# Query-block pair order (0, 3, 1, 2) inside the fused stick-breaking and forgetting attention pipeline

A Trainium2 kernel in raw Bass, reviewed for correctness before it was run.

## The reference

~~~python
import jax, jax.numpy as jnp
from jax import lax
import numpy as np
D_MODEL = 1024
BATCH = 1
SEQ = 1024
DEPTH = 1
CHUNK = 64
Q_BLOCK = 128
HEAD_DIM = 64
N_SB_HEADS = 8
N_FOX_HEADS = 8
SB_WIDTH = N_SB_HEADS * HEAD_DIM
FOX_WIDTH = N_FOX_HEADS * HEAD_DIM
N_BRANCHES = 2
D_FF = 2816
CONV_WIDTH = 3
EPS = 1e-6
OFF_SB = 0
OFF_FOX = OFF_SB + 3 * SB_WIDTH
OFF_FORGET = OFF_FOX + 3 * FOX_WIDTH
OFF_GATE = OFF_FORGET + N_FOX_HEADS
IN_COLS = OFF_GATE + N_BRANCHES * D_MODEL
kernel_name = "hybrid_stickbreak_fox_convffn"
def rms_norm(x, g):
    xf = x.astype(jnp.float32)
    y = xf * lax.rsqrt(jnp.mean(xf * xf, axis=-1, keepdims=True) + EPS)
    return y.astype(x.dtype) * g
def split_heads(t, n_heads):
    b, s, _ = t.shape
    return t.reshape(b, s, n_heads, HEAD_DIM).transpose(0, 2, 1, 3)
def merge_heads(t):
    b, h, s, d = t.shape
    return t.transpose(0, 2, 1, 3).reshape(b, s, h * d)
def stick_breaking_attention(q, k, v):
    seq = q.shape[2]
    scale = HEAD_DIM ** -0.5
    outs = []
    for start in range(0, seq, Q_BLOCK):
        end = start + Q_BLOCK
        qb = q[:, :, start:end]
        kp, vp = k[:, :, :end], v[:, :, :end]
        z = jnp.einsum("bhqd,bhkd->bhqk", qb, kp).astype(jnp.float32) * scale
        q_pos = start + jnp.arange(Q_BLOCK)[:, None]
        k_pos = jnp.arange(end)[None, :]
        strict = k_pos < q_pos
        log_fail = jnp.where(strict, jax.nn.log_sigmoid(-z), 0.0)
        after = lax.cumsum(log_fail, axis=3, reverse=True) - log_fail
        w = jnp.where(strict, jnp.exp(jax.nn.log_sigmoid(z) + after), 0.0)
        outs.append(jnp.einsum("bhqk,bhkd->bhqd", w.astype(v.dtype), vp))
    return jnp.concatenate(outs, axis=2)
def forgetting_attention(q, k, v, log_f):
    seq = q.shape[2]
    scale = HEAD_DIM ** -0.5
    c = lax.cumsum(log_f, axis=2)
    outs = []
    for start in range(0, seq, Q_BLOCK):
        end = start + Q_BLOCK
        qb = q[:, :, start:end]
        kp, vp = k[:, :, :end], v[:, :, :end]
        z = jnp.einsum("bhqd,bhkd->bhqk", qb, kp).astype(jnp.float32) * scale
        z = z + c[:, :, start:end, None] - c[:, :, None, :end]
        q_pos = start + jnp.arange(Q_BLOCK)[:, None]
        k_pos = jnp.arange(end)[None, :]
        z = jnp.where(k_pos <= q_pos, z, -jnp.inf)
        p = jax.nn.softmax(z, axis=-1)
        outs.append(jnp.einsum("bhqk,bhkd->bhqd", p.astype(v.dtype), vp))
    return jnp.concatenate(outs, axis=2)
def causal_depthwise_conv(u, w, b):
    c = u.shape[-1]
    y = lax.conv_general_dilated(
        u, w.astype(u.dtype)[:, None, :],
        window_strides=(1,), padding=[(CONV_WIDTH - 1, 0)],
        dimension_numbers=("NWC", "WIO", "NWC"), feature_group_count=c)
    return y + b
def setup_inputs(seed: int = 0) -> dict:
    key = jax.random.key(seed)
    ks = jax.random.split(key, 16)
    nrm = lambda k, shape, fan_in: jax.random.normal(k, shape, jnp.float32) * fan_in ** -0.5
    gain = lambda k, shape: 1.0 + 0.1 * jax.random.normal(k, shape, jnp.float32)
    return {
        "x": jax.random.normal(ks[0], (BATCH, SEQ, D_MODEL), jnp.float32),
        "g_mix": gain(ks[1], (DEPTH, D_MODEL)),
        "w_in": nrm(ks[2], (DEPTH, D_MODEL, IN_COLS), D_MODEL),
        "b_forget": jax.random.uniform(ks[3], (DEPTH, N_FOX_HEADS), jnp.float32, 1.0, 5.0),
        "b_gate": 0.01 * jax.random.normal(ks[4], (DEPTH, N_BRANCHES * D_MODEL), jnp.float32),
        "g_q": gain(ks[5], (DEPTH, HEAD_DIM)),
        "g_k": gain(ks[6], (DEPTH, HEAD_DIM)),
        "w_o_sb": nrm(ks[7], (DEPTH, SB_WIDTH, D_MODEL), SB_WIDTH),
        "w_o_fox": nrm(ks[8], (DEPTH, FOX_WIDTH, D_MODEL), FOX_WIDTH),
        "w_out": nrm(ks[9], (DEPTH, D_MODEL, D_MODEL), D_MODEL),
        "g_ffn": gain(ks[10], (DEPTH, D_MODEL)),
        "w_up": nrm(ks[11], (DEPTH, D_MODEL, 2 * D_FF), D_MODEL),
        "conv_w": nrm(ks[12], (DEPTH, CONV_WIDTH, 2 * D_FF), CONV_WIDTH),
        "conv_b": 0.01 * jax.random.normal(ks[13], (DEPTH, 2 * D_FF), jnp.float32),
        "w_down": nrm(ks[14], (DEPTH, D_FF, D_MODEL), D_FF),
    }
def reference(x, g_mix, w_in, b_forget, b_gate, g_q, g_k, w_o_sb, w_o_fox, w_out,
              g_ffn, w_up, conv_w, conv_b, w_down):
    b, s, _ = x.shape
    for layer in range(DEPTH):
        h = rms_norm(x, g_mix[layer])
        proj = h @ w_in[layer]
        q_sb = split_heads(proj[..., OFF_SB:OFF_SB + SB_WIDTH], N_SB_HEADS)
        k_sb = split_heads(proj[..., OFF_SB + SB_WIDTH:OFF_SB + 2 * SB_WIDTH], N_SB_HEADS)
        v_sb = split_heads(proj[..., OFF_SB + 2 * SB_WIDTH:OFF_FOX], N_SB_HEADS)
        q_fx = split_heads(proj[..., OFF_FOX:OFF_FOX + FOX_WIDTH], N_FOX_HEADS)
        k_fx = split_heads(proj[..., OFF_FOX + FOX_WIDTH:OFF_FOX + 2 * FOX_WIDTH], N_FOX_HEADS)
        v_fx = split_heads(proj[..., OFF_FOX + 2 * FOX_WIDTH:OFF_FORGET], N_FOX_HEADS)
        q_fx = rms_norm(q_fx, g_q[layer])
        k_fx = rms_norm(k_fx, g_k[layer])
        f_logit = (proj[..., OFF_FORGET:OFF_GATE] + b_forget[layer]).astype(jnp.float32)
        log_f = jax.nn.log_sigmoid(f_logit).transpose(0, 2, 1)
        gates = jax.nn.sigmoid(proj[..., OFF_GATE:] + b_gate[layer]).reshape(b, s, N_BRANCHES, D_MODEL)
        y_sb = merge_heads(stick_breaking_attention(q_sb, k_sb, v_sb)) @ w_o_sb[layer]
        y_fx = merge_heads(forgetting_attention(q_fx, k_fx, v_fx, log_f)) @ w_o_fox[layer]
        mixed = gates[:, :, 0] * y_sb + gates[:, :, 1] * y_fx
        x = x + mixed @ w_out[layer]
        h = rms_norm(x, g_ffn[layer])
        u = causal_depthwise_conv(h @ w_up[layer], conv_w[layer], conv_b[layer])
        gate, val = u[..., :D_FF], u[..., D_FF:]
        x = x + (jax.nn.silu(gate) * val) @ w_down[layer]
    return x
_drawn_inputs = setup_inputs
def setup_inputs(seed=0):
    import zlib
    import numpy as np
    out = dict(_drawn_inputs(seed))
    spreads = {}
    factors = {'b_gate': 25.936, 'g_q': 3.476, 'g_k': 3.37, 'conv_b': 8.0}
    for name, (base, spread) in spreads.items():
        noise = np.random.default_rng([zlib.crc32(name.encode()), seed]).standard_normal(out[name].shape)
        drawn = base * np.exp(spread * noise) if base else spread * noise
        out[name] = __import__('jax').numpy.asarray(drawn.astype(out[name].dtype))
    for name, factor in factors.items():
        out[name] = (out[name] * factor).astype(out[name].dtype)
    return out
~~~

## The kernel before

This version passed the check below.

Parts that the change does not touch are left out, as marked.

~~~python
from contextlib import ExitStack
import concourse.bass as bass
from concourse import mybir
F32 = mybir.dt.float32
F32R = mybir.dt.float32r
ALU = mybir.AluOpType
ACT = mybir.ActivationFunctionType
P = 128
S = 1024
D = 1024
H = 8
HD = 64
FF = 2816
EPS = 1e-6
NEG = -1e30
KT = D // P
TB = S // P
HALF = 512
FT = FF // P
PAIRS = H // 2
OFF_FOX = 3 * H * HD
OFF_FORGET = 2 * OFF_FOX
OFF_GATE = OFF_FORGET + H
SB, FX = 0, 1
def after(eng, sem, value):
    if isinstance(value, int) and value <= 0:
        return
    eng.wait_ge(sem, value)
BLOCKS = 4 * TB
SLOTS = BLOCKS + 4
CHUNK_MMS = 3 * KT
CHUNKS = [dict(target=(FX, SB)[k // 6], c=k % 6, start=3 * k, slots=3 if k < 11 else 2) for k in range(12)]
def block_of(n):
    return n // TB, n % TB, (n // TB) % 2, n // (2 * TB)
def chunk_at(n):
    for k in CHUNKS:
        if 0 <= n - k["start"] < k["slots"]:
            per = CHUNK_MMS // k["slots"]
            return k["target"], k["c"], per * (n - k["start"]), per * (n - k["start"] + 1)
    return None
def copied_at(n):
    for k in CHUNKS:
        if n == k["start"] + k["slots"]:
            return k["target"], k["c"]
    return None
def make_schedule(last):
    groups, aux, e, g = [[] for _ in range(SLOTS)], [None] * SLOTS, 0, 0
    for n in range(SLOTS):
        k = n - n % 2
        if k >= 4:
            q = (k - 4) // 2
            p = q % (TB // 2)
            mine = range(p + 1)
            split = (p + 2) // 2
            for j in (mine[:split] if n % 2 == 0 else mine[split:]):
                groups[n].append(dict(e=e, g=g, q=q, p=p, j=j, unit=(2 * q) // TB))
                e, g = e + 1, g + 1
        done = copied_at(n)
        if done and (done[1] >= 4 or done[0] == FX) and not (last and done[0] == SB):
            aux[n] = dict(e=e, c=done[1], target=done[0])
            e += 1
    return groups, aux, e, g
SCHEDULES = {last: make_schedule(last) for last in (False, True)}
EVENTS, NGROUPS = SCHEDULES[False][2:]
assert EVENTS % 2 == 0 and NGROUPS % 2 == 0
PRO_EVENTS = 2
def v_event(aux, target, c):
    return next(a["e"] for a in aux if a and a["target"] == target and a["c"] == c)
def last_event_of_pair(groups, q):
    return max(g["e"] for gs in groups for g in gs if g["q"] == q)
def last_group_of_pair(groups, q):
    return max(g["g"] for gs in groups for g in gs if g["q"] == q)
def build(nc, x, g_mix, w_in, b_forget, b_gate, g_q, g_k, w_o_sb, w_o_fox, w_out, g_ffn, w_up,
          conv_w, conv_b, w_down, out):
    o_dram = nc.dram_tensor("attn_out_t", (2 * PAIRS * P, S), F32, kind="Internal").ap()
    cum_dram = nc.dram_tensor("neg_cum_forget", (H, S), F32, kind="Internal").ap()
    x2_dram = nc.dram_tensor("mid_residual", (S, D), F32, kind="Internal").ap()
    win_v = w_in[0].rearrange("(k p) n -> p k n", p=P)
    wup_v = w_up[0].rearrange("(k p) n -> p k n", p=P)
    wosb_v = w_o_sb[0].rearrange("(k p) n -> p k n", p=P)
    wofx_v = w_o_fox[0].rearrange("(k p) n -> p k n", p=P)
    with ExitStack() as whole:
        def maker(ctx):
            def sb(name, shape, dt=F32):
                return ctx.enter_context(nc.sbuf_tensor(name, shape, dt))
            def ps(name, shape=(P, S)):
                return ctx.enter_context(nc.psum_tensor(name, list(shape), F32))
            def sem(name):
                return ctx.enter_context(nc.semaphore(name))
            return sb, ps, sem
        sb, _, _ = maker(whole)
        ident = sb("ident", [P, P])
        head_ones = sb("head_ones", [P, P])
        mask_f = sb("mask_f", [P, 2, P])
        maskr = sb("maskr", [P, 2, P], F32R)
        identr = sb("identr", [P, P], F32R)
        zero = sb("zero", [P, 1])
        zero3 = zero[:].rearrange("p (a b) -> p a b", a=1).to_broadcast([P, KT, P])
        cols = sb("cols", [P, 5, FT * 2])
        gqk = sb("gqk", [P, 4])
        bfc = sb("bfc", [H, 1])
        early = whole.enter_context(ExitStack())
        sbh, _, _ = maker(early)
        hTh = sbh("hTh", [P, KT, S], F32R)
        hTl = sbh("hTl", [P, KT, S], F32R)
        with ExitStack() as ctx:
            sb, ps, sem = maker(ctx)
            gain = sb("gain", [P, D])
            rows = sb("rows", [2 * FT, 5, P])
            xt = [sb(f"xt{j}", [P, D]) for j in range(2)]
            xn = [sb(f"xn{j}", [P, D]) for j in range(2)]
            stat = sb("stat", [P, 3, 2])
            turned = [ps(f"turned{j}") for j in range(2)]
            turned_c = ps("turned_c", (P, 512))
            gain_in, consts_in, small_in = sem("gain_in"), sem("consts_in"), sem("small_in")
            x_in = [sem(f"x_in{j}") for j in range(2)]
# ... lines 117 to 234 left out
        with ExitStack() as ctx:
# ... lines 236 to 275 left out
            def ordinal(i, target, c):
                return 8 + 12 * i + c + (6 if target == SB else 0)
            def qk_ordinal(i, target, c):
                return 4 + 8 * i + c + (4 if target == SB else 0)
            @block.sync
            def _(sp):
                def load(w, slot, col):
                    after(sp, w_low, w - 1)
                    sp.dma_start(raw[slot][:], win_v[:, :, bass.ds(col, P)]).then_inc(raw_in[slot], 16)
                def double_k(br, f):
                    sp.wait_ge(qk_low, f + 1)
                    sp.wait_ge(qk_high, f + 1)
                    for t in (kh, kl):
                        sp.dma_start(t[br][0][HD:P, :].bitcast(F32), t[br][0][0:HD, :].bitcast(F32)).then_inc(k_doubled[br], 16)
                        sp.dma_start(t[br][1][0:HD, :].bitcast(F32), t[br][1][HD:P, :].bitcast(F32)).then_inc(k_doubled[br], 16)
                def store(i, br):
                    sp.wait_ge(o_done, 16 * i + 8 * (br + 1))
                    sp.dma_start(o_dram[bass.ds((i + PAIRS * br) * P, P), :], ost[:]).then_inc(o_stored, 16)
                load(0, 0, OFF_FORGET)
                load(1, 1, 0)
# ... lines 296 to 329 left out
                    after(pool, proj_done, 2 * w - 2)
                    pool.tensor_tensor(wh[slot][:], raw[slot][:], zero3, ALU.add).then_inc(w_high, 1)
                    pool.wait_ge(w_high, w + 1)
                    pool.tensor_tensor(wl[slot][:], raw[slot][:], wh[slot][:].bitcast(F32), ALU.subtract).then_inc(w_low, 1)
                for w in range(4):
                    split(w, w // 2, w % 2)
                with pool.Fori(0, PAIRS - 1) as i:
                    for c in range(6):
                        split(4 + 6 * i + c, 2 + 3 * i + c // 2, c % 2)
                for c in range(3):
                    i = PAIRS - 1
                    split(4 + 6 * i + c, 2 + 3 * i + c // 2, c % 2)
            @block.tensor
            def _(pe):
                def multiply(k, slot, w, c, lo, hi):
                    if lo == 0:
                        pe.wait_ge(w_low, w + 1)
                        after(pe, staged, k)
                    t = slice(HALF * (c % 2), HALF * (c % 2) + HALF)
                    for n in range(lo, hi):
                        kt, kind = n // 3, n % 3
                        stat_ = wl if kind == 2 else wh
                        mov = hTl if kind == 1 else hTh
                        mm = pe.matmul(proj[:], stat_[slot][:, kt, :], mov[:, kt, t], start=(n == 0), stop=(n == CHUNK_MMS - 1))
                    if hi == CHUNK_MMS:
                        mm.then_inc(proj_done, 1)
                def turn_free(e, i):
                    after(pe, turned_h, PRO_EVENTS + EVENTS * i + max(e - 1, 0))
                    after(pe, turned_l, PRO_EVENTS + EVENTS * i + max(e - 1, 0))
                def turn_v(k, e):
                    pe.wait_ge(staged, k + 1)
                    for j in range(4):
                        mm = pe.transpose(turn_ps[e % 2][:, j * P:(j + 1) * P], stage[:, j * P:(j + 1) * P], ident[:])
                    mm.then_inc(turned, 1)
                for w in range(4):
                    for c in range(2):
                        k = 2 * w + c
                        multiply(k, w % 2, w, c, 0, CHUNK_MMS)
                        if w == 3:
                            turn_v(k, c)
                def iteration(i, last):
                    groups, aux = SCHEDULES[last][:2]
                    pending = None
                    def weigh(g):
                        slot, h, br = g["g"] % 2, g["unit"] % 2, g["unit"] // 2
                        pe.wait_ge(turned_h, PRO_EVENTS + EVENTS * i + g["e"] + 1)
                        pe.wait_ge(turned_l, PRO_EVENTS + EVENTS * i + g["e"] + 1)
                        if g["j"] == 0:
                            after(pe, o_done, 16 * i + g["q"])
                        diag = g["j"] == g["p"]
                        for kb in range(2):
                            for pt in (pth, ptl):
                                first = g["j"] == 0 and kb == 0 and pt is pth
                                final = diag and kb == 1 and pt is ptl
                                if diag and kb == 1:
                                    mm = pe.matmul(pv[:, P:2 * P], v[br][:, 2 * g["j"] + kb, h, :],
                                                   pt[slot][:, 2 * P:3 * P], start=False, stop=final)
                                else:
                                    mm = pe.matmul(pv[:, 0:2 * P], v[br][:, 2 * g["j"] + kb, h, :],
                                                   pt[slot][:, 2 * P * kb:2 * P * kb + 2 * P], start=first, stop=False)
                        mm.then_inc(pv_done, 1)
                    def score(n):
                        if n < BLOCKS:
                            unit, b, h, br = block_of(n)
                            if b == 0 and h == 0:
                                if br == SB:
                                    pe.wait_ge(qk_low, 8 * i + 4)
                                    pe.wait_ge(qk_high, 8 * i + 4)
                                else:
                                    pe.wait_ge(qk_low, qk_ordinal(i, FX, 3) + 1)
                                    pe.wait_ge(qk_high, qk_ordinal(i, FX, 3) + 1)
                                pe.wait_ge(k_doubled[br], 64 * i + 64)
                            after(pe, score_used, BLOCKS * i + max(n - 1, 0))
                            width = P * (b + 1)
                            for c0 in range(0, width, HALF):
                                c1 = min(c0 + HALF, width)
                                o = scores[n % 2]
                                q_t = qs[br][h][:, b * P:(b + 1) * P]
                                pe.matmul(o[:, c0:c1], q_t, kh[br][h][:, c0:c1], start=True, stop=False)
                                mm = pe.matmul(o[:, c0:c1], q_t, kl[br][h][:, c0:c1], start=False, stop=(c1 < width))
                            mm = pe.matmul(o[:, width - P:width], identr[:], maskr[:, br, :], start=False, stop=True)
                            mm.then_inc(scored, 1)
                    def project(chunk, part, parts):
                        if chunk:
                            target, c, lo, hi = chunk
                            tile = (0 if target == FX else 3) + c // 2
                            cut = [lo + (hi - lo) * p // parts for p in (part, part + 1)]
                            multiply(ordinal(i, target, c), tile % 2, 4 + 6 * i + tile, c, *cut)
                    for n in range(SLOTS):
                        chunk = chunk_at(n)
                        if last and chunk and chunk[0] == SB:
                            chunk = None
                        for g in groups[n]:
                            blk = 2 * g["q"] + 1
                            if blk < 2 * TB:
                                pe.wait_ge(sb_w, 16 * i + blk + 1)
                            else:
                                pe.wait_ge(fx_w, 16 * i + blk - 15)
                            turn_free(g["e"], i)
                            o, col = turn_ps[g["e"] % 2], 0
                            for kb in (2 * g["j"], 2 * g["j"] + 1):
                                for b in (2 * g["p"], 2 * g["p"] + 1):
                                    if kb <= b:
                                        mm = pe.transpose(o[:, col:col + P], prob[b][:, kb * P:(kb + 1) * P], ident[:])
                                        col += P
                            mm.then_inc(turned, 1)
                            if pending is not None:
                                weigh(pending)
                            pending = g
                            if g is groups[n][0]:
                                score(n)
                            project(chunk, groups[n].index(g), len(groups[n]))
                        if not groups[n]:
                            score(n)
                            project(chunk, 0, 1)
                        a = aux[n]
                        if a:
                            turn_free(a["e"], i)
                            if a["c"] >= 4:
                                turn_v(ordinal(i, a["target"], a["c"]), a["e"])
                            else:
                                pe.wait_ge(squared, 4 * i + a["c"] + 1)
                                pe.matmul(turn_ps[a["e"] % 2][:], head_ones[:], sqt[:], start=True, stop=True).then_inc(turned, 1)
                    weigh(pending)
                with pe.Fori(0, PAIRS - 1) as i:
                    iteration(i, False)
                iteration(PAIRS - 1, True)
            @block.scalar
            def _(act):
# ... lines 459 to 490 left out
                for c in range(6):
                    k = 2 + c
                    stage_copy(k, c, HD ** -0.5 if c < 2 else 1.0, c if c else 0, 1 if c == 5 else 0)
                    act.wait_ge(staged, k + 1)
                    if c < 4:
                        split_high(SB, c, c)
                    else:
                        act.wait_ge(turned, c - 4 + 1)
                        v_high(SB, c, c - 4)
                def iteration(i, last):
                    groups, aux = SCHEDULES[last][:2]
                    e0 = PRO_EVENTS + EVENTS * i
                    def group_high(g):
                        w = (4 if g["j"] < g["p"] else 3) * P
                        act.wait_ge(turned, e0 + g["e"] + 1)
                        after(act, pv_done, NGROUPS * i + max(g["g"] - 1, 0))
                        act.activation(pth[g["g"] % 2][:, 0:w], turn_ps[g["e"] % 2][:, 0:w], ACT.Copy).then_inc(turned_h, 1)
                    for n in range(SLOTS + 1):
                        gs = groups[n] if n < SLOTS else []
                        copied = copied_at(n)
                        if copied and not (last and copied[0] == SB):
                            target, c = copied
                            k = ordinal(i, target, c)
                            e_before = 0
                            if c == 5:
                                e_before = e0 + v_event(aux, target, 4) + 1
                            elif c == 0:
                                if target == FX:
                                    e_before = e0
                                else:
                                    e_before = e0 + v_event(aux, FX, 5) + 1
                            stage_copy(k, c, HD ** -0.5 if (target == SB and c < 2) else 1.0,
                                       qk_ordinal(i, target, min(c, 4)), e_before)
                        if n >= 6 and n % 2 == 0:
                            q = (n - 6) // 2
                            h = (2 * q // TB) % 2
                            act.wait_ge(pv_done, NGROUPS * i + last_group_of_pair(groups, q) + 1)
                            after(act, o_done, 16 * i + max(q - 1, 0))
                            src, dst = (slice(HD, P), slice(0, HD)) if h == 0 else (slice(0, HD), slice(HD, P))
                            act.activation(otmp[q % 2][dst, :], pv[src, 0:2 * P], ACT.Copy).then_inc(half_out, 1)
                        if copied and copied[0] == FX and copied[1] < 4:
                            act.wait_ge(staged, ordinal(i, *copied) + 1)
                            act.activation(sqt[:], stage[:], ACT.Square).then_inc(squared, 1)
                        fin = copied_at(n - 1) if n else None
                        if fin and last and fin[0] == SB:
                            fin = None
                        fin_e = aux[n - 1]["e"] if fin and aux[n - 1] else None
                        if fin and fin[0] == FX and fin[1] < 4:
                            act.wait_ge(turned, e0 + fin_e + 1)
                            act.activation(sqt[:], turn_ps[fin_e % 2][:], ACT.Ln, scale=1.0 / HD, bias=eps_t[:, 0:1]).then_inc(turned_h, 1)
                            act.wait_ge(turned_h, e0 + fin_e + 1)
                            act.activation(sqt[:], sqt[:], ACT.Exp, scale=-0.5).then_inc(inv_rms, 1)
                        if fin and fin[1] >= 4:
                            act.wait_ge(turned, e0 + fin_e + 1)
                            after(act, pv_done, NGROUPS * i + (0 if fin[0] == FX else NGROUPS // 2))
                            v_high(fin[0], fin[1], fin_e)
                        if n < BLOCKS:
                            unit, b, h, br = block_of(n)
                        if gs:
                            group_high(gs[0])
                        if n < 2 * TB:
                            pr, s = prob[b], scores[n % 2]
                            act.wait_ge(scored, BLOCKS * i + n + 1)
                            after(act, turned, e0 + (last_event_of_pair(groups, n // 2 - 4) + 1 if n >= TB else 0))
                            if n == 5:
                                act.wait_ge(cum_stored, 16)
                            act.activation(pr[:], s[:, 0:P * (b + 1)], ACT.Abs).then_inc(absd, 1)
                            act.wait_ge(absd, 16 * i + n + 1)
                            act.activation(pr[:], pr[:], ACT.Exp, scale=-1.0).then_inc(expd, 1)
                            for g in gs[1:]:
                                group_high(g)
                            act.wait_ge(expd, 16 * i + n + 1)
                            act.activation(pr[:], pr[:], ACT.Ln, bias=1.0).then_inc(lned, 1)
                        else:
                            for g in gs[1:]:
                                group_high(g)
                        if 1 <= n <= 2 * TB:
                            pb = prob[(n - 1) % TB]
                            act.wait_ge(score_used, BLOCKS * i + n)
                            act.activation(pb[:], pb[:], ACT.Exp).then_inc(sb_w, 1)
                        if 2 * TB <= n < BLOCKS:
                            act.wait_ge(score_used, BLOCKS * i + n + 1)
                            act.activation(prob[b][:], prob[b][:], ACT.Exp, scale=-1.0, bias=row_max[:, n:n + 1],
                                           accum_out=den[:, n:n + 1]).then_inc(fx_exp, 1)
                        if fin:
                            target, c = fin
                            if c < 4:
                                if c == 0:
                                    after(act, scored, BLOCKS * i + (0 if target == FX else 16))
                                if target == FX:
                                    act.wait_ge(turned_l, e0 + fin_e + 1)
                                else:
                                    act.wait_ge(staged, ordinal(i, target, c) + 1)
                                split_high(target, c, qk_ordinal(i, target, c))
                with act.Fori(0, PAIRS - 1) as i:
                    iteration(i, False)
                iteration(PAIRS - 1, True)
            @block.vector
            def _(dve):
                dve.memset(eps_t[:], EPS).then_inc(eps_set, 1)
                def split_low(target, c):
                    t = slice(HALF * (c % 2), HALF * (c % 2) + HALF)
                    hi = qs[target] if c < 2 else kh[target]
                    lo = qs[target] if c < 2 else kl[target]
                    a, b = slice(0, HD), slice(HD, P)
                    dve.tensor_tensor(lo[0][b if c < 2 else a, t], stage[a, :], hi[0][a, t].bitcast(F32), ALU.subtract)
                    dve.tensor_tensor(lo[1][a if c < 2 else b, t], stage[b, :], hi[1][b, t].bitcast(F32), ALU.subtract).then_inc(qk_low, 1)
                def v_low(target, c, e):
                    t = slice(4 * (c % 2), 4 * (c % 2) + 4)
                    for h in range(2):
                        d = dve.tensor_tensor(v[target][:, t, h, HD:P],
                                              turn_ps[e % 2][:].rearrange("p (t h c) -> p t h c", h=2, c=HD)[:, :, h, :],
                                              v[target][:, t, h, 0:HD].bitcast(F32), ALU.subtract)
                    d.then_inc(turned_l, 1)
                for c in range(2):
                    xg = prob[6][0:H, 0:HALF] if c == 0 else prob[5][0:H, 0:HALF]
                    dve.wait_ge(fg, 2)
                    dve.tensor_scalar(xg, xg, 0.0, None, ALU.min).then_inc(fgd, 1)
                dve.wait_ge(fg, 4)
                dve.wait_ge(fgd, 2)
                dve.tensor_tensor_scan(prob[7][0:H, 0:HALF], prob[7][0:H, 0:HALF], prob[6][0:H, 0:HALF], 0.0, ALU.add, ALU.subtract).then_inc(fgd, 1)
                dve.wait_ge(fgd, 3)
                dve.tensor_tensor_scan(prob[7][0:H, HALF:S], prob[7][0:H, HALF:S], prob[5][0:H, 0:HALF], prob[7][0:H, HALF - 1:HALF], ALU.add, ALU.subtract).then_inc(fgd, 1)
                for c in range(6):
                    if c < 4:
                        dve.wait_ge(qk_high, c + 1)
                        split_low(SB, c)
                    else:
                        dve.wait_ge(turned_h, c - 4 + 1)
                        v_low(SB, c, c - 4)
                def iteration(i, last):
                    groups, aux = SCHEDULES[last][:2]
                    e0 = PRO_EVENTS + EVENTS * i
                    def group_low(g):
                        w = (4 if g["j"] < g["p"] else 3) * P
                        dve.wait_ge(turned_h, e0 + g["e"] + 1)
                        dve.tensor_tensor(ptl[g["g"] % 2][:, 0:w], turn_ps[g["e"] % 2][:, 0:w],
                                          pth[g["g"] % 2][:, 0:w].bitcast(F32), ALU.subtract).then_inc(turned_l, 1)
                    for n in range(SLOTS + 1):
                        gs = groups[n] if n < SLOTS else []
                        if n >= 6 and n % 2 == 0:
                            q = (n - 6) // 2
                            h, br, p = (2 * q // TB) % 2, q // 8, q % (TB // 2)
                            r = slice(0, HD) if h == 0 else slice(HD, P)
                            dve.wait_ge(half_out, 16 * i + q + 1)
                            if q % 8 == 0:
                                after(dve, o_stored, 32 * i + 16 * br)
                            dve.tensor_tensor(ost[r, 2 * P * p:2 * P * (p + 1)], pv[r, 0:2 * P], otmp[q % 2][r, :], ALU.add).then_inc(o_done, 1)
                        if n < BLOCKS:
                            unit, b, h, br = block_of(n)
                        if 2 * TB < n <= BLOCKS:
                            m = n - 1
                            f = m - 2 * TB
                            dve.wait_ge(fx_exp, 16 * i + f + 1)
                            dve.reciprocal(rden[:, m:m + 1], den[:, m:m + 1]).then_inc(inv_den, 1)
                            dve.wait_ge(inv_den, 16 * i + f + 1)
                            dve.tensor_scalar(prob[m % TB][:], prob[m % TB][:], rden[:, m:m + 1], None, ALU.mult).then_inc(fx_w, 1)
                        fin = copied_at(n - 1) if n else None
                        if fin and last and fin[0] == SB:
                            fin = None
                        fin_e = aux[n - 1]["e"] if fin and aux[n - 1] else None
                        def finish_aux():
                            if not fin:
                                return
                            target, c = fin
                            if c >= 4:
                                dve.wait_ge(turned_h, e0 + fin_e + 1)
                                v_low(target, c, fin_e)
                            elif target == FX:
                                dve.wait_ge(inv_rms, 4 * i + c + 1)
                                dve.scalar_tensor_tensor(out=stage[:], in0=stage[:], scalar=gqk[:, 2:3] if c < 2 else gqk[:, 1:2],
                                                         in1=sqt[:], op0=ALU.mult, op1=ALU.mult).then_inc(turned_l, 1)
                        finish_aux()
                        if gs:
                            group_low(gs[0])
                        if n < 2 * TB:
                            pr, s, w = prob[b], scores[n % 2], P * (b + 1)
                            dve.wait_ge(lned, 16 * i + n + 1)
                            dve.scalar_tensor_tensor(out=pr[:], in0=s[:, 0:w], scalar=0.0, in1=pr[:], op0=ALU.max, op1=ALU.add).then_inc(summed, 1)
                            for g in gs[1:]:
                                group_low(g)
                            dve.wait_ge(summed, 16 * i + n + 1)
                            dve.tensor_tensor_scan(pr[:, ::-1], pr[:, ::-1], pr[:, ::-1], 0.0, ALU.add, ALU.bypass).then_inc(scanned, 1)
                            dve.wait_ge(scanned, 16 * i + n + 1)
                            dve.tensor_tensor(pr[:], s[:, 0:w], pr[:], ALU.subtract).then_inc(score_used, 1)
                        elif n < BLOCKS:
                            w = P * (b + 1)
                            dve.wait_ge(scored, BLOCKS * i + n + 1)
                            dve.wait_ge(turned, e0 + last_event_of_pair(groups, n // 2 - 4) + 1)
                            if b == 0 and h == 0:
                                dve.wait_ge(cum_in, 32 * i + 32)
                            dve.memset(tick[:, n:n + 1], 0.0)
                            dve.tensor_tensor_reduce(out=prob[b][:], in0=scores[n % 2][:, 0:w], in1=cumf[h][:, 0:w], scale=-1.0,
                                                     scalar=3.0e38, op0=ALU.add, op1=ALU.min,
                                                     accum_out=row_max[:, n:n + 1]).then_inc(score_used, 1)
                            for g in gs[1:]:
                                group_low(g)
                        else:
                            for g in gs[1:]:
                                group_low(g)
                        if fin and fin[1] < 4:
                            dve.wait_ge(qk_high, qk_ordinal(i, *fin) + 1)
                            split_low(*fin)
                with dve.Fori(0, PAIRS - 1) as i:
                    iteration(i, False)
                iteration(PAIRS - 1, True)
        mixing = whole.enter_context(ExitStack())
        sbm, _, _ = maker(mixing)
        mix = sbm("mix", [P, KT, S])
        with ExitStack() as ctx:
            sb, ps, sem = maker(ctx)
            raw = [sb(f"raw3{j}", [P, KT, P]) for j in range(2)]
            wh = [sb(f"wh3{j}", [P, KT, P], F32R) for j in range(2)]
            wl = [sb(f"wl3{j}", [P, KT, P], F32R) for j in range(2)]
            oh = sb("oh", [P, KT, S], F32R)
            ol = sb("ol", [P, KT, S], F32R)
            sig = [sb(f"sig{b}", [P, S]) for b in range(2)]
            gate_ps = [ps(f"gate{b}") for b in range(2)]
            y_ps = [ps(f"y{b}") for b in range(2)]
            o_in = [sem(f"o_in{j}") for j in range(2)]
            o_high, o_low = sem("o_high"), sem("o_low")
            raw_in = [sem(f"raw3_in{j}") for j in range(2)]
            w_high, w_low, w_used = sem("w3_high"), sem("w3_low"), sem("w3_used")
            gated, y_done = sem("gate_done"), sem("y_done")
            sig_done, mulled, mixed = sem("sig_done"), sem("mulled"), sem("mixed")
            block = ctx.enter_context(nc.Block())
            @block.sync
            def _(sp):
                def gate(m, b, slot):
                    sp.dma_start(raw[slot][:], win_v[:, :, bass.ds(OFF_GATE + D * b + m * P, P)]).then_inc(raw_in[slot], 16)
                def branches(m, slot):
                    sp.dma_start(raw[slot][:, 0:4, :], wosb_v[:, :, bass.ds(m * P, P)]).then_inc(raw_in[slot], 16)
                    sp.dma_start(raw[slot][:, 4:8, :], wofx_v[:, :, bass.ds(m * P, P)]).then_inc(raw_in[slot], 16)
                def weights(m, j):
                    sp.wait_ge(w_low, 3 * m - 1)
                    gate(m, 0, j)
                    sp.wait_ge(w_low, 3 * m + 1)
                    gate(m, 1, 1 - j)
                    branches(m, j)
                gate(0, 0, 0)
                gate(0, 1, 1)
                for k in range(KT):
                    after(sp, o_low, k - 1)
                    sp.dma_start(sig[k % 2][:], o_dram[k * P:(k + 1) * P, :]).then_inc(o_in[k % 2], 16)
                    if k == 0:
                        sp.wait_ge(w_low, 1)
                        branches(0, 0)
                weights(1, 1)
                with sp.Fori(1, KT // 2) as i:
                    weights(2 * i, 0)
                    weights(2 * i + 1, 1)
            @block.gpsimd
            def _(pool):
                def split(m, i, j, t):
# ... lines 745 to 757 left out
            def _(pe):
                def product(o, slot, kts, first_kt, mh, ml):
                    for kt in kts:
                        for stat_, mov in ((wh, mh), (wh, ml), (wl, mh)):
                            for c in range(2):
                                mm = pe.matmul(o[:, HALF * c:HALF * c + HALF], stat_[slot][:, kt, :],
                                               mov[:, kt, HALF * c:HALF * c + HALF],
                                               start=(kt == kts[0] and stat_ is wh and mov is mh),
                                               stop=(kt == kts[-1] and stat_ is wl))
                    return mm
                def output_tile(m, j):
                    for b in range(2):
# ... lines 770 to 1069 left out
        with ExitStack() as ctx:
# ... lines 1071 to 1083 left out
            QT = HALF // P
# ... lines 1085 to 1177 left out
_INS = ["x", "g_mix", "w_in", "b_forget", "b_gate", "g_q", "g_k", "w_o_sb", "w_o_fox", "w_out",
        "g_ffn", "w_up", "conv_w", "conv_b", "w_down"]
def kernel(**inputs):
# ... lines 1181 to 1185 left out
    for name in _INS:
        a = np.ascontiguousarray(inputs[name])
        arrays[f"in_{name}"] = a
        args.append(nc.dram_tensor(f"in_{name}", a.shape, mybir.dt.from_np(a.dtype), kind="ExternalInput").ap())
    out = nc.dram_tensor("out", (1, S, D), F32, kind="ExternalOutput").ap()
    build(nc, *args, out)
    r = run_bass_kernel_spmd(nc, [arrays], core_ids=[0])
    return r.results[0]["out"]
~~~

## The change

The change visits the four pairs of query blocks of each head in the order 0, 3, 1, 2 instead of ascending, so that long and short causal rows alternate and the load on TensorE, ScalarE and VectorE is more even across slots. `PAIR_ORDER` maps a position in the unit to a pair. `block_of`, the transpose and weight groups of `make_schedule`, and the output columns in `ost` take the block index from it. First-block and buffer-release waits are restated in terms of the position `n`.

~~~diff
--- before.py
+++ after.py
@@ -26,13 +26,14 @@
     if isinstance(value, int) and value <= 0:
         return
     eng.wait_ge(sem, value)
 BLOCKS = 4 * TB
+PAIR_ORDER = (0, 3, 1, 2)
 SLOTS = BLOCKS + 4
 CHUNK_MMS = 3 * KT
 CHUNKS = [dict(target=(FX, SB)[k // 6], c=k % 6, start=3 * k, slots=3 if k < 11 else 2) for k in range(12)]
 def block_of(n):
-    return n // TB, n % TB, (n // TB) % 2, n // (2 * TB)
+    return n // TB, 2 * PAIR_ORDER[n % TB // 2] + n % 2, (n // TB) % 2, n // (2 * TB)
 def chunk_at(n):
     for k in CHUNKS:
         if 0 <= n - k["start"] < k["slots"]:
             per = CHUNK_MMS // k["slots"]
@@ -48,9 +49,9 @@
     for n in range(SLOTS):
         k = n - n % 2
         if k >= 4:
             q = (k - 4) // 2
-            p = q % (TB // 2)
+            p = PAIR_ORDER[q % (TB // 2)]
             mine = range(p + 1)
             split = (p + 2) // 2
             for j in (mine[:split] if n % 2 == 0 else mine[split:]):
                 groups[n].append(dict(e=e, g=g, q=q, p=p, j=j, unit=(2 * q) // TB))
@@ -390,9 +391,9 @@
                         mm.then_inc(pv_done, 1)
                     def score(n):
                         if n < BLOCKS:
                             unit, b, h, br = block_of(n)
-                            if b == 0 and h == 0:
+                            if n % (2 * TB) == 0:
                                 if br == SB:
                                     pe.wait_ge(qk_low, 8 * i + 4)
                                     pe.wait_ge(qk_high, 8 * i + 4)
                                 else:
@@ -551,9 +552,9 @@
                         if n < 2 * TB:
                             pr, s = prob[b], scores[n % 2]
                             act.wait_ge(scored, BLOCKS * i + n + 1)
                             after(act, turned, e0 + (last_event_of_pair(groups, n // 2 - 4) + 1 if n >= TB else 0))
-                            if n == 5:
+                            if n == 2 * PAIR_ORDER.index(3):
                                 act.wait_ge(cum_stored, 16)
                             act.activation(pr[:], s[:, 0:P * (b + 1)], ACT.Abs).then_inc(absd, 1)
                             act.wait_ge(absd, 16 * i + n + 1)
                             act.activation(pr[:], pr[:], ACT.Exp, scale=-1.0).then_inc(expd, 1)
@@ -629,9 +630,9 @@
                     for n in range(SLOTS + 1):
                         gs = groups[n] if n < SLOTS else []
                         if n >= 6 and n % 2 == 0:
                             q = (n - 6) // 2
-                            h, br, p = (2 * q // TB) % 2, q // 8, q % (TB // 2)
+                            h, br, p = (2 * q // TB) % 2, q // 8, PAIR_ORDER[q % (TB // 2)]
                             r = slice(0, HD) if h == 0 else slice(HD, P)
                             dve.wait_ge(half_out, 16 * i + q + 1)
                             if q % 8 == 0:
                                 after(dve, o_stored, 32 * i + 16 * br)
@@ -676,9 +677,9 @@
                         elif n < BLOCKS:
                             w = P * (b + 1)
                             dve.wait_ge(scored, BLOCKS * i + n + 1)
                             dve.wait_ge(turned, e0 + last_event_of_pair(groups, n // 2 - 4) + 1)
-                            if b == 0 and h == 0:
+                            if n == 2 * TB:
                                 dve.wait_ge(cum_in, 32 * i + 32)
                             dve.memset(tick[:, n:n + 1], 0.0)
                             dve.tensor_tensor_reduce(out=prob[b][:], in0=scores[n % 2][:, 0:w], in1=cumf[h][:, 0:w], scale=-1.0,
                                                      scalar=3.0e38, op0=ALU.add, op1=ALU.min,
~~~

## The check

The check is the build for the chip, then a run in the instruction-level simulator with its race detector on. The run must end, and the outputs must be finite and agree with the reference within bounds. The ways it can end:

A. it passes
B. a data race: two accesses to the same memory (SBUF, PSUM or DRAM) that nothing orders, a PSUM bank conflict among them
C. a semaphore race: a wait that different increments can meet, or an increment or clear that is not ordered with a wait and can change what the wait sees
D. deadlock or hang: instructions wait on each other for ever, whether the build finds the cycle, the simulator stops, or the run times out
E. NaN or inf turns up in an output or on the way
F. wrong values: finite, but they differ from the reference by more than the check allows
G. a read of memory that was never written or still holds another tile's data, or an access out of bounds
H. the build refuses the kernel: no space, an operand or instruction that the hardware rules do not allow, or a check of the builder such as low-precision accumulation
I. the chip stops the program with an error

## The review, before the run

With the new `block_of`, positions 0..7 of a unit hold blocks b = 0, 1, 6, 7, 2, 3, 4, 5. Every place that treats `n % TB` as the block index must therefore go through the map.

**Checked and found consistent**
- Score width, mask column and `q_t` in `score` all use `b` from `block_of`.
- Transposes read `prob[2p]` and `prob[2p+1]`, with `p = PAIR_ORDER[q % (TB // 2)]`. Group widths and `diag` follow `p`.
- Group counts per unit are 1, 4, 2, 3, still 10. NGROUPS, EVENTS and their parity are unchanged, and no slot holds more than two groups.
- `ost` columns use the mapped `p`. `o_done` and `o_stored` still count by `q`.
- The first-block tests `n % (2 * TB) == 0` and `n == 2 * TB` are the same slots as before.
- Reuse of `prob[b]` eight positions later names the same b, so `last_event_of_pair(groups, n // 2 - 4)` still guards it.
- The forget-gate scratch lies in `prob[5..7]`. The first overwrite is now at n = 2 (b = 6), and `n == 2 * PAIR_ORDER.index(3)` puts the `cum_stored` wait there. The store itself is in lines not shown.
- The semaphore totals are unchanged, and no new cycle of waits shows up.

**Least trusted: two accesses still index by position**

ScalarE's final exponential of the stick-breaking half is unchanged: `pb = prob[(n - 1) % TB]`, followed by `act.activation(pb[:], pb[:], ACT.Exp).then_inc(sb_w, 1)`. Trace it for i = 0:
- n = 1 and n = 2 take `prob[0]` and `prob[1]`, which is right.
- n = 3 should finish position 2, which lives in `prob[6]`, but it takes `prob[2]`. So far only `prob[0]`, `prob[1]`, `prob[6]` and `prob[7]` have been filled, and the shown prologue uses only `prob[5..7]`. `prob[2]` is first filled by `Abs` at n = 4.
- n = 4 reads `prob[3]` (filled at n = 5) and n = 5 reads `prob[4]` (filled at n = 6).
- n = 6 reads `prob[5]`, of which the prologue touched only `[0:H, 0:HALF]`.

The instruction at n = 3 thus reads 384 columns that this phase never wrote. The simulator's fill there is NaN unless the address was used by the first scope. The wait on `score_used` passes, because it counts blocks and not buffers.

`sb_w` still counts up. PE at slot 6 passes `sb_w >= 4` and transposes `prob[6]` and `prob[7]`, which hold log weights with masked entries near -1e30. A run that got that far would give huge outputs, with overflow in the later norm.

The forgetting half has the twin: `dve.tensor_scalar(prob[m % TB][:], prob[m % TB][:], rden[:, m:m + 1], ...)`. At m = 18 it scales `prob[2]` instead of `prob[6]`.

**Races that follow from the same indexing**
- At n = 23, VectorE scales `prob[6]` (m = 22) before its slot-23 `group_low`. PE transposes `prob[6]` for q = 9 in slots 22 and 23. The wait on `fx_exp` orders nothing against PE's slot-23 reads, so this is a real cross-engine race.
- ScalarE's `Exp` on `prob[3]` at n = 4 and `Abs` on `prob[3]` at n = 5 have no completion wait between them. The kernel waits on `absd` between such same-engine pairs elsewhere.
- `Exp` on `prob[6]` at n = 7 comes after `group_high(gs[1:])` has waited for PE's last read, so it is ordered.

**Which shows first**

The never-written read at n = 3 of the first trip precedes both races and any output comparison. If the NaN is tolerated because `Abs` overwrites it at n = 4, the race detector is next. A NaN check on the activation result would report the same event as E.

The build has no reason to refuse: shapes agree, since each wrong buffer is used whole.

Chances: A 1%, B 25%, C 1%, D 2%, E 19%, F 11%, G 40%, H 1%, I 0%.

Forecast: G

## The result

The version read memory that it had not written, or went out of bounds.

~~~text
RuntimeError: Attempt to read data for sbuf tensor prob2 (id: 47) accessed memory that's uninitialized
~~~

## The repair

A later version passed the same check. Against the failing version:

~~~diff
--- before.py
+++ after.py
@@ -547,32 +547,32 @@
                             v_high(fin[0], fin[1], fin_e)
                         if n < BLOCKS:
                             unit, b, h, br = block_of(n)
                         if gs:
                             group_high(gs[0])
                         if n < 2 * TB:
                             pr, s = prob[b], scores[n % 2]
                             act.wait_ge(scored, BLOCKS * i + n + 1)
                             after(act, turned, e0 + (last_event_of_pair(groups, n // 2 - 4) + 1 if n >= TB else 0))
-                            if n == 2 * PAIR_ORDER.index(3):
+                            if n == 2 * min(PAIR_ORDER.index(3), PAIR_ORDER.index(2)):
                                 act.wait_ge(cum_stored, 16)
                             act.activation(pr[:], s[:, 0:P * (b + 1)], ACT.Abs).then_inc(absd, 1)
                             act.wait_ge(absd, 16 * i + n + 1)
                             act.activation(pr[:], pr[:], ACT.Exp, scale=-1.0).then_inc(expd, 1)
                             for g in gs[1:]:
                                 group_high(g)
                             act.wait_ge(expd, 16 * i + n + 1)
                             act.activation(pr[:], pr[:], ACT.Ln, bias=1.0).then_inc(lned, 1)
                         else:
                             for g in gs[1:]:
                                 group_high(g)
                         if 1 <= n <= 2 * TB:
-                            pb = prob[(n - 1) % TB]
+                            pb = prob[block_of(n - 1)[1]]
                             act.wait_ge(score_used, BLOCKS * i + n)
                             act.activation(pb[:], pb[:], ACT.Exp).then_inc(sb_w, 1)
                         if 2 * TB <= n < BLOCKS:
                             act.wait_ge(score_used, BLOCKS * i + n + 1)
                             act.activation(prob[b][:], prob[b][:], ACT.Exp, scale=-1.0, bias=row_max[:, n:n + 1],
                                            accum_out=den[:, n:n + 1]).then_inc(fx_exp, 1)
                         if fin:
                             target, c = fin
                             if c < 4:
@@ -639,19 +639,20 @@
                             dve.tensor_tensor(ost[r, 2 * P * p:2 * P * (p + 1)], pv[r, 0:2 * P], otmp[q % 2][r, :], ALU.add).then_inc(o_done, 1)
                         if n < BLOCKS:
                             unit, b, h, br = block_of(n)
                         if 2 * TB < n <= BLOCKS:
                             m = n - 1
                             f = m - 2 * TB
                             dve.wait_ge(fx_exp, 16 * i + f + 1)
                             dve.reciprocal(rden[:, m:m + 1], den[:, m:m + 1]).then_inc(inv_den, 1)
                             dve.wait_ge(inv_den, 16 * i + f + 1)
-                            dve.tensor_scalar(prob[m % TB][:], prob[m % TB][:], rden[:, m:m + 1], None, ALU.mult).then_inc(fx_w, 1)
+                            pb = prob[block_of(m)[1]]
+                            dve.tensor_scalar(pb[:], pb[:], rden[:, m:m + 1], None, ALU.mult).then_inc(fx_w, 1)
                         fin = copied_at(n - 1) if n else None
                         if fin and last and fin[0] == SB:
                             fin = None
                         fin_e = aux[n - 1]["e"] if fin and aux[n - 1] else None
                         def finish_aux():
                             if not fin:
                                 return
                             target, c = fin
                             if c >= 4:
~~~

## Which parts matter

Each of these was run through the same check:

- only the part of the repair at lines 556 to 556 (from `if n == 2 * PAIR_ORDER.index(3):`) of the failing version: read memory that it had not written, or went out of bounds, as before
- only the part of the repair at lines 569 to 569 (from `pb = prob[(n - 1) % TB]`) of the failing version: failed with a data race ("RaceCondition: Single-core race (core 0) / WRITE(prob6) without proper synchronization with prior op READ(prob6) which is PE instruction #728, but this WRITE is only synchronized with PE instructions through #719. / Prior Instruction I-1669 :  PE Matmult wait:S[turned_l]>=R[PE_tmp_1651] out=[dt.float32@turn1_set:[[512, 128], [1, 128]]] in=[dt.float32@ident_set:[[128, 128], [1, 128]], dt.float32@prob6_set+512:[[896, 128], [1, 128]]] start_tensor_calc=True stop_tensor_calc=True is_transpose=True tile_size=(128, 128) tile_position=(0, 0) ")
- only the part of the repair at lines 648 to 648 (from `dve.tensor_scalar(prob[m % TB][:], prob[m % TB][:], rden[:, m:m + 1], `) of the failing version: read memory that it had not written, or went out of bounds, as before
- the repair without its part at lines 556 to 556 (from `if n == 2 * PAIR_ORDER.index(3):`) of the failing version: passed the check
- the repair without its part at lines 569 to 569 (from `pb = prob[(n - 1) % TB]`) of the failing version: read memory that it had not written, or went out of bounds, as before
- the repair without its part at lines 648 to 648 (from `dve.tensor_scalar(prob[m % TB][:], prob[m % TB][:], rden[:, m:m + 1], `) of the failing version: failed with a data race ("RaceCondition: Single-core race (core 0) / WRITE(prob6) without proper synchronization with prior op READ(prob6) which is PE instruction #728, but this WRITE is only synchronized with PE instructions through #719. / Prior Instruction I-1669 :  PE Matmult wait:S[turned_l]>=R[PE_tmp_1651] out=[dt.float32@turn1_set:[[512, 128], [1, 128]]] in=[dt.float32@ident_set:[[128, 128], [1, 128]], dt.float32@prob6_set+512:[[896, 128], [1, 128]]] start_tensor_calc=True stop_tensor_calc=True is_transpose=True tile_size=(128, 128) tile_position=(0, 0) ")

## Why

**The fault.** The change makes `block_of(n)` return `b = 2 * PAIR_ORDER[n % TB // 2] + n % 2`. With `PAIR_ORDER = (0, 3, 1, 2)`, positions 0 to 7 of a unit hold blocks 0, 1, 6, 7, 2, 3, 4, 5. Block `b` is computed in `prob[b]`. Two later steps, one slot behind, still find their buffer by position:

- ScalarE: `pb = prob[(n - 1) % TB]`, the last exponential of the stick-breaking half.
- VectorE: `dve.tensor_scalar(prob[m % TB][:], prob[m % TB][:], rden[:, m:m + 1], None, ALU.mult)`, the normalisation of the forgetting half.

**How the message comes about.** In the first trip, slots 0 to 3 fill `prob[0]`, `prob[1]`, `prob[6]` and `prob[7]`. At n = 1 and n = 2, position and block agree. At n = 3, ScalarE should finish position 2, which is block 6, but (3 - 1) % 8 = 2 gives `prob[2]`. That buffer is first written by `Abs` at n = 4. The wait `act.wait_ge(score_used, BLOCKS * i + n)` is met, because it counts finished blocks and does not care which buffer they are in. The read of `prob[2]` is the reported one: "sbuf tensor prob2 (id: 47) accessed memory that's uninitialized".

**What the repair does, by the runs of parts.**

- `pb = prob[block_of(n - 1)[1]]` (line 569) is needed. Without it the run still reads unwritten memory. With it alone, that error is gone and a race follows.
- `pb = prob[block_of(m)[1]]` (line 648) is also needed. Without it the run fails with the race on `prob6`. Alone it leaves the first error in place.
- The `min(...)` at line 556 does nothing here. `PAIR_ORDER.index(3)` is 1 and `PAIR_ORDER.index(2)` is 3, so both forms give n = 2, and the repair without it passed. The two forms differ only for an order that puts pair 2 ahead of pair 3.

**The race, counted.** The source `prob6_set+512` with row step 896 is block 6, `kb` = 4, so j = 2. That is the first group of the odd slot of pair 3. In the forgetting half this means slot 23 or 31.

At n = 23, m = 22 and 22 % 8 = 6, so VectorE writes `prob[6]`. Its wait on `fx_exp` reaches back, through ScalarE's `group_high`, to the second group of slot 22. After that group's last transpose, PE issues four `weigh` matmuls and four `project` matmuls. The next instruction is the first transpose of slot 23. From #719 this makes #728, as the message says.

Slot 31 has the same spacing. The matmuls and transposes shown up to its first transpose, however, already number 830, counting one per instruction. Slot 23 of the first trip has 658 shown before it, with the earlier scope's left out, so it is the one that fits.

**Cure or silence.** Both index repairs are cures. They put each step back on the buffer its block occupies, and no wait was added. Mapped, block 6 is normalised at n = 19, before its transposes in slots 22 and 23, which wait for it.

**Not settled.** The first message names no instruction. That it is the `Exp` at n = 3 follows from the code and from the line 569 runs. What the outputs would have been if both checks had been off was not run.

## On a chip

It would do harm on a chip, by the code: the final exponential at n = 3 of the first trip would run over leftover bytes of `prob[2]`, PE would transpose `prob[6]` before its exponential, and the forgetting half would scale the wrong blocks. The overlap of VectorE's write to `prob[6]` with PE's reads is a real hazard too, since the Trainium skill's page "Trainium Architecture — The Big Picture" says that engines run in parallel and are ordered only by semaphores. No run on a chip is shown.

## The review in hindsight

The review was right in letter and cause. The deciding step was to write out the positions as blocks "0, 1, 6, 7, 2, 3, 4, 5" and to hold every use of `n % TB` against that list. The two uses that failed were `pb = prob[(n - 1) % TB]` and the `tensor_scalar` on `prob[m % TB]`. It placed the first bad read at n = 3 on `prob[2]`, the tensor that the tool named.

It also predicted the second failure. It wrote that at n = 23 VectorE scales `prob[6]` and that "The wait on `fx_exp` orders nothing against PE's slot-23 reads". The run with only line 569 repaired reports a race on `prob6`, and its instruction count fits that slot.

It hedged chiefly between an unwritten read, a NaN and the race, with a smaller share for wrong values, because it could not tell which the simulator reports first. It did not treat the `cum_stored` line as a fault, and the repair without its change there passed.

## What to carry to other kernels

When a change replaces "position equals index" by a permutation, list every expression that derived the index from the position, including those one step behind such as `(n - 1) % TB` and those under another name such as `m % TB`. Write out the first few positions with real numbers and check that writer, in-place updaters and readers all name the same buffer. A counting semaphore shows that enough blocks are finished, not that the buffer about to be touched is one of them. After the first such index is repaired, look for its twin: here the first error hid a second fault of the same kind, a race.
